# A change to a kernel

A Trainium2 kernel in raw Bass. Each change is traced through the code before it is run; then its result is given, and at the end why.

## The inputs

From the reference program:

~~~python
D_MODEL = 1024
BATCH = 1
SEQ = 1024
DEPTH = 2
N_MIXERS = 2
N_LAYERS_A = (DEPTH + 1) // 2
N_LAYERS_B = DEPTH // 2
D_FF = 4 * D_MODEL
EPS = 1e-6
CHUNK = 128
A_WIDTH = 2 * D_MODEL
A_GROUPS = 8
A_GROUP_DIM = A_WIDTH // A_GROUPS
B_HEADS = 16
B_HEAD_DIM = D_MODEL // B_HEADS
Q_BLOCK = 128
kernel_name = "hybrid_gmlp_stickbreaking_trunk"
_drawn_inputs = setup_inputs
def setup_inputs(seed: int = 0) -> dict:
    key = jax.random.key(seed)
    ks = jax.random.split(key, 16)
    f32 = jnp.float32
    def nrm(k, shape, scale):
        return jax.random.normal(k, shape, f32) * scale
    x = jax.random.normal(ks[0], (BATCH, SEQ, D_MODEL), f32)
    norm_mix_pre = 1.0 + nrm(ks[1], (DEPTH, D_MODEL), 0.02)
    norm_mix_post = 1.0 + nrm(ks[2], (DEPTH, D_MODEL), 0.02)
    norm_ffn_pre = 1.0 + nrm(ks[3], (DEPTH, D_MODEL), 0.02)
    norm_ffn_post = 1.0 + nrm(ks[4], (DEPTH, D_MODEL), 0.02)
    a_w_in = nrm(ks[5], (N_LAYERS_A, D_MODEL, 2 * A_WIDTH), D_MODEL ** -0.5)
    a_v_g = 1.0 + nrm(ks[6], (N_LAYERS_A, A_WIDTH), 0.02)
    a_v_b = nrm(ks[7], (N_LAYERS_A, A_WIDTH), 0.02)
    a_w_s = nrm(ks[8], (N_LAYERS_A, A_GROUPS, CHUNK, CHUNK), CHUNK ** -0.5)
    a_b_s = 1.0 + nrm(ks[9], (N_LAYERS_A, A_GROUPS, CHUNK), 0.01)
    a_w_out = nrm(ks[10], (N_LAYERS_A, A_WIDTH, D_MODEL), A_WIDTH ** -0.5)
    b_w_qkv = nrm(ks[11], (N_LAYERS_B, D_MODEL, 3 * D_MODEL), D_MODEL ** -0.5)
    b_w_out = nrm(ks[12], (N_LAYERS_B, D_MODEL, D_MODEL), D_MODEL ** -0.5)
    mlp_w1 = nrm(ks[13], (DEPTH, D_MODEL, D_FF), D_MODEL ** -0.5)
    mlp_w2 = nrm(ks[14], (DEPTH, D_FF, D_MODEL), D_FF ** -0.5)
    return {"x": x, "norm_mix_pre": norm_mix_pre, "norm_mix_post": norm_mix_post,
            "norm_ffn_pre": norm_ffn_pre, "norm_ffn_post": norm_ffn_post,
            "a_w_in": a_w_in, "a_v_g": a_v_g, "a_v_b": a_v_b, "a_w_s": a_w_s,
            "a_b_s": a_b_s, "a_w_out": a_w_out, "b_w_qkv": b_w_qkv, "b_w_out": b_w_out,
            "mlp_w1": mlp_w1, "mlp_w2": mlp_w2}
def setup_inputs(seed=0):
    import zlib
    import numpy as np
    out = dict(_drawn_inputs(seed))
    spreads = {}
    factors = {'norm_mix_post': 2.898,
     'norm_ffn_pre': 3.342,
     'norm_ffn_post': 10.38,
     'a_v_g': 33.901,
     'a_v_b': 33.476,
     'a_b_s': 49.698}
    for name, (base, spread) in spreads.items():
        noise = np.random.default_rng([zlib.crc32(name.encode()), seed]).standard_normal(out[name].shape)
        drawn = base * np.exp(spread * noise) if base else spread * noise
        out[name] = __import__('jax').numpy.asarray(drawn.astype(out[name].dtype))
    for name, factor in factors.items():
        out[name] = (out[name] * factor).astype(out[name].dtype)
    return out
~~~

## The kernel

This version passes the check below. Parts that the changes do not touch are left out, as marked.

~~~python
from contextlib import ExitStack
import concourse.bass as bass
import concourse.mybir as mybir
from concourse.alu_op_type import AluOpType as ALU
F32, F32R, BF16 = mybir.dt.float32, mybir.dt.float32r, mybir.dt.bfloat16
ACT = mybir.ActivationFunctionType
P = 128
D = 1024
TOK = 1024
NT = TOK // P
KT = D // P
FF = 4 * D
AW = 2 * D
GROUPS = 8
UC = 256
US = KT * UC
HALF = 512
HEADS, HD = 16, 64
# ... lines 19 to 21 left out
PASSES = ((0, 0), (0, 1), (1, 0))
CH_A, CH_M = AW // UC, FF // UC
U_V = 0
U_A = U_V + AW // UC
U_M0 = U_A + 2 * CH_A
U_V2 = U_M0 + 2 * CH_M
U_QK = U_V2 + D // UC
U_O = U_QK + 2 * D // UC
U_M1 = U_O + D // UC
U_END = U_M1 + 2 * CH_M
FI_V = 0
FI_A = FI_V + NT * AW // UC
FI_M0 = FI_A + 4 * CH_A
FI_V2 = FI_M0 + 4 * CH_M
FI_QK = FI_V2 + NT * D // UC
# ... lines 37 to 42 stand in the diff
BI_M0 = BI_A + 4 * CH_A + 16 * (CH_A - 1)
BI_M1 = BI_M0 + 16 * (CH_M - 1)
AI_A, AI_M0, AI_M1 = 0, 4 * CH_A, 4 * CH_A + 4 * CH_M
def wait(eng, sem, value):
# ... lines 47 to 52 stand in the diff
        with eng.Fori(1, n - 1) as i:
            emit(i)
    if n > 1:
        emit(n - 1)
def mix_item(c):
    return BI_A if isinstance(c, int) and c == 0 else c * 20 + (BI_A - 16)
def s_end(c, bi0, per, extra):
    return bi0 if isinstance(c, int) and c < 0 else c * per + (bi0 + extra + 16)
QP = NT // 2
# ... lines 62 to 70 left out
def build(nc, x, g_mix_pre, g_mix_post, g_ffn_pre, g_ffn_post, w_in, v_g, v_b, w_s, b_s, w_aout,
          w_qkv, w_bout, w1, w2, out):
    ctx = ExitStack()
    with ctx:
        def sem(name):
            return ctx.enter_context(nc.semaphore(name))
        place = [-(-nc.sbuf_base // 64) * 64]
        def at(name, shape, dt, offset=None):
            size = 4 if dt != BF16 else 2
            for s in shape[1:]:
                size *= s
            if offset is None:
                offset = place[0]
                place[0] += -(-size // 32) * 32
                assert place[0] <= 229344, (name, place[0])
            return nc.alloc_sbuf_tensor_at(name, shape, dt, offset=offset)
        hT = [at("hT_hi", [P, KT, TOK], F32R), at("hT_lo", [P, KT, TOK], F32R)]
        o_acc = place[0]
        acc = at("acc", [P, NT, D], F32)
        o_a = place[0]
        a_buf = [[at(f"a{b}_{s}", [P, 2, TOK], F32R) for s in ("hi", "lo")] for b in range(2)]
        stage = at("stage", [P, US], F32)
        wt = [[at(f"w{b}_{s}", [P, US], F32R) for s in ("hi", "lo")] for b in range(2)]
        vring = at("vring", [P, 2, NT, UC], F32, o_acc)
        v2ring = [at(f"v2ring{b}", [P, 4, NT, 2, HD], F32R, o_acc + b * 16384) for b in range(2)]
        q_st = [at(f"q_st{b}", [P, TOK], F32R, o_acc + b * 16384) for b in range(2)]
# ... lines 97 to 103 stand in the diff
        wsT = at("wsT", [P, GROUPS, 2, P], F32R)
        rs_bc = at("rs_bc", [P, GROUPS * P], F32)
        bs_bc = at("bs_bc", [P, GROUPS * P], F32)
        relu = [at(f"relu{b}", [P, HALF], F32, o_const + b * 2048) for b in range(2)]
        o_low = at("o_low", [HD, 2, HALF], F32, o_const)
        o_sum = at("o_sum", [P, 2, HALF], F32, o_const + 4096)
        o_scr = place[0]
        xt = [at(f"xt{b}", [P, D], F32) for b in range(4)]
# ... lines 112 to 115 left out
        vst = at("vst", [P, NT, UC], F32, o_scr)
        vn = [at("vn_hi", [P, NT, UC], F32R, o_scr + 8192), at("vn_lo", [P, NT, UC], F32R, o_scr + 16384)]
        ut = at("ut", [P, 4, HALF], F32, o_scr + 24576)
# ... lines 119 to 125 stand in the diff
        ident_bf = at("ident_bf", [P, P], BF16)
        mask_bf = at("mask_bf", [P, P], BF16)
# ... lines 128 to 131 left out
        stats = at("stats", [P, NT, AW // UC, 6], F32, o_mix)
# ... lines 133 to 140 left out
        psum = ctx.enter_context(nc.psum_tensor("psum", [P, 8, HALF], F32))
        z_ps = [psum[:, 2 * b:2 * b + 2, :].rearrange("p a n -> p (a n)") for b in range(2)]
        xres = [nc.dram_tensor(f"x_res{n}", (TOK, D), F32, kind="Internal").ap() for n in range(3)]
        v_dram = nc.dram_tensor("v_gelu", (AW // UC, P, NT * UC), F32, kind="Internal").ap()
# ... lines 145 to 151 left out
        unit_hi = sem("unit_hi")
        unit_ready = sem("unit_ready")
        front_psum = sem("front_psum")
        act_evac = sem("act_evac")
        dve_evac = sem("dve_evac")
        front_hi = sem("front_hi")
        hT_psum = sem("hT_psum")
# ... lines 159 to 164 stand in the diff
        consts = sem("consts")
        eps_set = sem("eps_set")
# ... lines 167 to 170 left out
        x_in = [sem(f"x_in{b}") for b in range(4)]
        g_in = sem("g_in")
        x_out = sem("x_out")
# ... lines 174 to 179 stand in the diff
        v_stats = sem("v_stats")
        v_out = [sem(f"v_out{b}") for b in range(2)]
        v_norm = sem("v_norm")
        v_sqrt = sem("v_sqrt")
        v_in = sem("v_in")
        vn_nat = sem("vn_nat")
        vn_hi = sem("vn_hi")
        vn_lo = sem("vn_lo")
        bb_set = sem("bb_set")
        gate = sem("gate")
        qk_out = [sem(f"qk_out{b}") for b in range(2)]
# ... lines 191 to 196 left out
        rows_set = sem("rows_set")
# ... lines 198 to 207 left out
        block = ctx.enter_context(nc.Block())
        def cols(w, c):
# ... lines 210 to 215 stand in the diff
        def _(sp):
            def unit(n, src, dst):
                wait(sp, unit_ready, n)
                sp.dma_start(dst, src).then_inc(unit_landed, 16)
            def load_x(b, t):
                if t >= 4:
                    if b < 4:
                        sp.wait_ge(pre, 2 * (NT * b + t - 3))
                    if b:
                        sp.wait_ge(x_out, 16 * (NT * (b - 1) + t - 3))
                elif t == 0:
                    wait(sp, pre, 2 * NT * b)
                    wait(sp, x_out, 16 * NT * (b - 1))
                sp.dma_start(xt[t % 4][:], x_from[b][t]).then_inc(x_in[t % 4], 16)
            def load_g(b):
                wait(sp, pre, 2 * NT * min(b, 4))
                if b:
                    g = (g_mix_post, g_ffn_post)[(b - 1) % 2][(b - 1) // 2:(b - 1) // 2 + 1, :]
                    sp.dma_start(gpost[:], g.to_broadcast([P, D])).then_inc(g_in, 16)
                if b < 4:
                    g = (g_mix_pre, g_ffn_pre)[b % 2][b // 2:b // 2 + 1, :]
                    sp.dma_start(gpre[:], g.to_broadcast([P, D])).then_inc(g_in, 16)
# ... lines 238 to 269 stand in the diff
            unit(U_V, cols(w_in, AW // UC), stage_c)
            for t in range(2, 4):
                load_x(0, t)
            boundary(0)
            unit(U_V + 1, cols(w_in, AW // UC + 1), stage_c)
            sp.dma_start(ws_nat[:], w_s.rearrange("g t s -> t g s")).then_inc(ws_in, 16)
            sp.dma_start(bs_bc[:], b_s.rearrange("(o g) t -> o (g t)", o=1).to_broadcast([P, GROUPS * P])).then_inc(vecs, 16)
            with nc.allow_non_contiguous_dma("two vectors of 2048 values"):
                sp.dma_start(vg_c[:], v_g.rearrange("o (c p) -> p (o c)", p=P)).then_inc(vecs, 16)
# ... lines 279 to 285 stand in the diff
            load_g(1)
            unit(U_M0, cols(w1[0], 0), stage_c)
            boundary(1)
            def mlp_rest(u0, layer):
                def load_up(c):
                    unit(u0 + 2 * c - 1, cols(w1[layer], c), stage_c)
                def step(i):
                    load_up(2 * i + 1)
# ... lines 294 to 310 left out
            def load_qk(h, b):
                wait(sp, z_done, h * NT - NT)
# ... lines 313 to 317 left out
            def load_v(h, b):
                wait(sp, av_done, h * GH - GH)
                sp.dma_start(v_st[b][:].rearrange("p t d -> p (t d)").bitcast(F32),
                             v2_dram[bass.ds(h, 1)].rearrange("o p f -> (o p) f").bitcast(F32)).then_inc(vh_in[b], 16)
# ... lines 322 to 350 left out
        def _(pool):
# ... lines 352 to 363 left out
            def lo(n, b):
                pool.wait_ge(unit_hi, n + 1)
                pool.tensor_tensor(wt[b][1][:], stage[:], wt[b][0][:].bitcast(F32), ALU.subtract).then_inc(unit_ready, 1)
# ... lines 367 to 371 left out
            with pool.Fori(1, (U_O + 2) // 2) as i:
                lo(2 * i, 0)
                lo(2 * i + 1, 1)
            def stick_mult(k, r):
# ... lines 376 to 379 left out
                pool.tensor_tensor(brk[m][e][:, c0:c1], brk[m][e][:, c0:c1], stick[m][e][:, c0 + 1:c1 + 1],
                                   ALU.mult).then_inc(a_done, 1)
# ... lines 382 to 388 stand in the diff
        def _(pe):
            def t_item(evac, fi, bank, ub, f, half):
                wait(pe, evac[0], fi - (3 + evac[1]))
                n = 0
                for k in range(KT):
                    for sw, sh in PASSES:
                        mm = pe.matmul(psum[:, bank, :], wt[ub][sw][:, k * UC + f * P:k * UC + (f + 1) * P],
# ... lines 396 to 399 left out
            def n_item(evac, fi, bank, ub, t, before=3, c0=0):
                if before is not None:
                    wait(pe, evac[0], fi - (before + evac[1]))
                n = 0
                for k in range(KT):
                    for sh, sw in PASSES:
                        mm = pe.matmul(psum[:, bank, c0:c0 + UC], hT[sh][:, k, t * P:(t + 1) * P],
                                       wt[ub][sw][:, k * UC:(k + 1) * UC],
# ... lines 408 to 420 stand in the diff
                for q in range(2):
                    wait(pe, hT_done, HB * b + 2 * t + q - 1)
                    for j in range(4):
                        k = 4 * q + j
                        mm = pe.transpose(psum[:, 2 + q, j * P:(j + 1) * P], h_nat[t % 2][:, k * P:(k + 1) * P], ident[:])
                    mm.then_inc(hT_psum, 1)
            def ready(n):
                pe.wait_ge(unit_ready, n + 1)
            ACT_EV, DVE_EV = (act_evac, 0), (dve_evac, FI_V2)
# ... lines 430 to 433 left out
            for t in range(NT):
                pe.wait_ge(hT_done, 2 * t + 2)
                n_item(ACT_EV, FI_V + t, 4 + t // 2, 0, t, None, (t % 2) * UC).then_inc(front_psum, 1)
# ... lines 437 to 439 left out
            for t in range(NT):
                n_item(ACT_EV, FI_V + NT + t, t % 4, 1, t, None if t < 4 else 3).then_inc(front_psum, 1)
                if t == 3:
                    pe.wait_ge(ws_masked, 1)
                    pe.wait_ge(act_evac, FI_V + NT)
                    for q in range(2):
                        for j in range(4):
                            mm = pe.transpose(psum[:, 4 + q, j * P:(j + 1) * P], ws_nat[:, 4 * q + j, :], ident[:])
                        mm.then_inc(back_psum, 1)
            for q in range(2):
                pe.wait_ge(back_evac, q + 1)
                for s in range(2):
                    mm = pe.matmul(psum[:, 6 + q, :], ones[:], wsT[:, 4 * q:4 * q + 4, s, :],
                                   start=(s == 0), stop=(s == 1))
                mm.then_inc(back_psum, 1)
            def n_units(evac, u0, fi0, i):
                for b in range(2):
                    ready(i * 2 + (u0 + b))
                    for t in range(NT):
                        n_item(evac, i * (2 * NT) + (fi0 + NT * b + t), t % 4, b, t).then_inc(front_psum, 1)
            with pe.Fori(1, AW // UC // 2) as i:
                n_units(ACT_EV, U_V, FI_V, i)
            def chunk_phase(u0, fi0, bi0, ai0, c_n, mix, tail, norm=None, gap=0):
                per = 20 if mix else 16
                def mixing(c, j):
                    half, f = j // 2, j % 2
                    bi = mix_item(c) + j
                    if j == 0:
                        pe.wait_ge(vn_lo, c + 1)
                    pe.wait_ge(back_evac, bi - 1)
                    for t in range(4 * half, 4 * half + 4):
                        bank, c0 = 4 + 2 * (j % 2) + (t % 4) // 2, (t % 2) * 2 * P
                        for sv in range(2):
                            mm = pe.matmul(psum[:, bank, c0:c0 + 2 * P], vn[sv][:, t, f * P:(f + 1) * P],
                                           wsT[:, bass.ds(c, 1)].rearrange("p g s n -> p (g s n)"),
                                           start=(sv == 0), stop=(sv == 1))
                    mm.then_inc(back_psum, 1)
                def up(c, first=False):
                    if first and norm is not None:
                        transposes(norm, NT - 2)
                    ready(u0 + 2 * c - (0 if first else 1))
                    if first and norm is not None:
                        pe.wait_ge(hT_done, HB * norm + NT)
                    for half in range(2):
                        if first and norm is not None and half:
                            pe.wait_ge(hT_done, HB * (norm + 1))
                        for f in range(2):
# ... lines 487 to 493 stand in the diff
                def behind_mix(j):
                    return {0: 1, 1: 2, 2: 2}.get(j, 3) if mix else 3
                def down(c, ab):
# ... lines 497 to 505 stand in the diff
                    up(2 * i + 1)
                    if isinstance(i, int) and i == c_n // 2 - 1:
                        return
                    down(2 * i, 0)
                    up(2 * i + 2)
# ... lines 511 to 534 stand in the diff
            for t in range(NT):
                before = 3 if t >= 4 else 1 if t < 2 else None
                n_item(DVE_EV, FI_V2 + NT + t, t % 4, 1, t, before).then_inc(front_psum, 1)
            with pe.Fori(1, D // UC // 2) as i:
                n_units(DVE_EV, U_V2, FI_V2, i)
            with pe.Fori(0, D // UC) as i:
                for b in range(2):
                    ready(i * 2 + (U_QK + b))
# ... lines 543 to 549 stand in the diff
                    pe.wait_ge(qk_in[hb], (i + k // (2 * NT)) * (6 * 16) + 6 * 16)
                wait(pe, brk_done, i * (2 * NT) + (k - 1))
                s = (tb + 1) * P
                for c0 in range(0, s, HALF):
                    c1 = c0 + max(2 * P, min(HALF, s - c0))
                    for n in range(2):
                        mm = pe.matmul(z_ps[zb][:, c0:c1], q_st[hb][:, tb * P:(tb + 1) * P], k_st[hb][n][:, c0:c1],
                                       start=(n == 0), stop=(n == 1 and c1 < s))
                mm = pe.matmul(z_ps[zb][:, s - P:s], ident_bf[:], mask_bf[:], start=False, stop=True)
                mm.then_inc(z_done, 1)
            def to_keys(i, n, g):
# ... lines 561 to 563 left out
                wait(pe, aT_lo, i * (2 * GH) + (gi - 1))
                for p in (2 * g, 2 * g + 1):
                    for e in range(2):
# ... lines 567 to 570 left out
                        mm = pe.transpose(psum[:, 4 + gi % 2, at_col:at_col + P], brk[m][e][:, col:col + P], ident[:])
                mm.then_inc(aT_psum, 1)
            def values(i, n, g):
# ... lines 574 to 576 left out
                if g == 0 and n % 2 == 0:
                    wait(pe, o_add, i * 4 + (n // 2 - 1))
                pe.wait_ge(aT_lo, i * (2 * GH) + (groups_before(n) + g + 1))
                for p in (2 * g, 2 * g + 1):
                    for s in range(2):
                        mm = pe.matmul(psum[:, 6 + m // 2, (m % 2) * 2 * P:(m % 2 + 1) * 2 * P],
                                       v_st[hb][:, 2 * m + 1 - p, :], aT[n % 2][s][:, p * 2 * P:(p + 1) * 2 * P],
                                       start=(p == 0 and s == 0), stop=(p == 2 * m + 1 and s == 1))
                mm.then_inc(av_done, 1)
            def att_step(i):
                first, last = isinstance(i, int) and i == 0, isinstance(i, int) and i == HEADS // 2 - 1
# ... lines 588 to 594 stand in the diff
                        scores(i, 2 * n + 4)
                    here = pair(n) + 1
                    before = 0 if first and n == 0 else pair(n - 1) + 1
                    for g in range(max(here, before)):
                        if g < here:
                            to_keys(i, n, g)
                        if g < before:
# ... lines 602 to 612 left out
            for u in range(D // UC):
                ready(U_O + u)
                last = u == D // UC - 1
                for t in range(NT):
                    before = 3 if not last or t < 2 else 1
                    n_item(DVE_EV, FI_O + u * NT + t, t % (2 if last else 4), u % 2, t, before).then_inc(front_psum, 1)
                    if last and t >= 2:
                        if t == 2:
                            pe.wait_ge(dve_evac, FI_M1 - NT - FI_V2)
                        transposes(3, t - 2)
            pe.wait_ge(dve_evac, FI_M1 - FI_V2)
            chunk_phase(U_M1, FI_M1, BI_M1, AI_M1, CH_M, False, None, norm=3, gap=ACT_GAP)
        @block.scalar
        def _(act):
            def hi(n, b):
                act.wait_ge(unit_landed, n * 16 + 16)
                act.activation(wt[b][0][:], stage[:], ACT.Copy).then_inc(unit_hi, 1)
            def square_m(b, t):
                n = NT * (b - 1) + t
                if b == 3:
                    act.wait_ge(dve_evac, FI_M1 - FI_V2 - NT + t + 1)
                else:
                    act.wait_ge(back_evac, TAIL[b] + 2 * t + 2)
                wait(act, m_sq, n)
                act.wait_ge(x_sq, NT * b + t if b < 4 else NT * 4)
                act.activation(junk[:], acc[:, t, :], ACT.Square, accum_out=ss[:, 0, t:t + 1]).then_inc(m_sq, 1)
                act.wait_ge(m_sq, n + 1)
                act.activation(rt[:, 0, t:t + 1], ss[:, 0, t:t + 1], ACT.Sqrt, bias=eps[:, 0:1], scale=1.0 / D).then_inc(m_rt, 1)
# ... lines 641 to 647 stand in the diff
                if b:
                    act.wait_ge(m_sq, n - NT + 1)
                act.activation(junk[:], xt[t % 4][:], ACT.Square, accum_out=ss[:, 1, t:t + 1]).then_inc(x_sq, 1)
                act.wait_ge(x_sq, n + 1)
                act.activation(rt[:, 1, t:t + 1], ss[:, 1, t:t + 1], ACT.Sqrt, bias=eps[:, 0:1], scale=1.0 / D).then_inc(x_rt, 1)
            def take_hi(b, t):
                for q in range(2):
                    act.wait_ge(hT_psum, HB * b + 2 * t + q + 1)
                    act.activation(hT[0][:, 4 * q:4 * q + 4, t * P:(t + 1) * P],
                                   psum[:, 2 + q, :].rearrange("p (k n) -> p k n", k=4), ACT.Copy).then_inc(front_hi, 1)
            def boundary(b, u_next=None, freed=None):
                for t in range(NT):
# ... lines 660 to 672 stand in the diff
                    take_hi(b, NT - 1)
                    act.wait_ge(*freed)
                    hi(u_next + 1, 1)
# ... lines 676 to 684 left out
            def v_store(u, b):
                act.dma_start(v_dram[bass.ds(u, 1)].rearrange("o p f -> (o p) f"),
                              vring[:, b].rearrange("p t f -> p (t f)")).then_inc(v_out[b], 16)
            for t in range(NT):
                act.wait_ge(front_psum, FI_V + t + (2 if t % 2 == 0 else 1))
# ... lines 690 to 694 left out
            for t in range(NT):
                act.wait_ge(front_psum, FI_V + NT + t + 1)
                act.activation(vring[:, 1, t, :], psum[:, t % 4, 0:UC], ACT.Gelu).then_inc(act_evac, 1)
                if t == 3:
                    for q in range(2):
                        act.wait_ge(back_psum, q + 1)
# ... lines 701 to 721 left out
            def gate_chunk(c, ab):
                if not (isinstance(c, int) and c == 0):
                    act.wait_ge(back_psum, s_end(c - 2, BI_A, 20, 8))
                    hi(c * 2 + U_A, 0)
                wait(act, vn_nat, c + 1)
                if not (isinstance(c, int) and c == 0):
                    act.wait_ge(back_psum, mix_item(c - 1) + 4)
                act.activation(vn[0][:], vst[:], ACT.Copy).then_inc(vn_hi, 1)
                def gelu(j):
                    act.wait_ge(front_psum, c * 4 + (FI_A + j + 1))
                    wait(act, ch_lo, c * 4 + (j - 3))
                    act.activation(ut[:, j, :], psum[:, j, :], ACT.Gelu).then_inc(act_evac, 1)
                def gated_hi(j):
                    act.wait_ge(back_evac, mix_item(c) + (j + 1))
                    act.wait_ge(back_psum, s_end(c - 2, BI_A, 20, 8))
                    act.activation(a_buf[ab][0][:, j % 2, (j // 2) * HALF:(j // 2 + 1) * HALF], ut[:, j, :],
                                   ACT.Copy).then_inc(ch_hi, 1)
                gelu(0)
                gelu(1)
# ... lines 741 to 749 stand in the diff
                    gate_chunk(0, 0)
                gate_chunk(2 * i + 1, 1)
                if not (isinstance(i, int) and i == CH_A // 2 - 1):
                    gate_chunk(2 * i + 2, 0)
            iterate(act, CH_A // 2, gate_step)
            boundary(1, U_M0, (back_psum, BI_M0))
            def mlp(u0, fi0, ai0, bi0, gap=0):
                def chunk(c, ab):
                    if not (isinstance(c, int) and c == 0):
                        act.wait_ge(back_psum, s_end(c - 2, bi0, 16, 0))
# ... lines 760 to 773 stand in the diff
                    chunk(2 * i + 1, 1)
                    if not (isinstance(i, int) and i == CH_M // 2 - 1):
                        chunk(2 * i + 2, 0)
                iterate(act, CH_M // 2, step)
            mlp(U_M0, FI_M0, AI_M0, BI_M0)
            boundary(2, U_V2, (back_psum, BI_M1))
            for u in range(D // UC):
                b = u % 2
                if u >= 2:
                    act.wait_ge(v2_out[b], 64 * (u // 2))
# ... lines 784 to 790 stand in the diff
                for j in range(4):
                    act.dma_start(v2_dram[4 * u + j].bitcast(F32),
                                  v2ring[b][:, j].rearrange("p t s d -> p (t s d)").bitcast(F32)).then_inc(v2_out[b], 16)
            def qk_step(i):
                for b in range(2):
                    if not (isinstance(i, int) and i == 0):
                        act.wait_ge(qk_out[b], i * 32)
                    for j in range(4):
                        act.wait_ge(front_psum, i * 8 + (FI_QK + 4 * b + j + 1))
                        act.activation(a_buf[b][0][:, j % 2, (j // 2) * HALF:(j // 2 + 1) * HALF], psum[:, j, :],
                                       ACT.Copy).then_inc(front_hi, 1)
                    hi(i * 2 + (U_QK + b + 2), b)
                    act.wait_ge(dve_evac, i * 8 + (FI_QK - FI_V2 + 4 * b + 4))
                    for s in range(2):
                        act.dma_start(qk_dram[s].rearrange("(u p) n -> p u n", p=P)[:, bass.ds(4 * i + 2 * b, 2), :].bitcast(F32),
                                      a_buf[b][s][:].bitcast(F32)).then_inc(qk_out[b], 16)
# ... lines 807 to 814 stand in the diff
                act.wait_ge(z_done, i * (2 * NT) + (k + 1))
                wait(act, a_done, i * (2 * NT) + (k - NT + 1))
                act.activation(stick[m][e][:, (1 - e) * P:(2 * m + 2) * P], z_ps[e][:, 0:(tb + 1) * P],
                               ACT.Sigmoid, scale=-SCALE).then_inc(keep_done, 1)
            def break_tile(i, k):
                _, m, e, tb = tile_of(k)
                wait(act, aT_psum, i * (2 * GH) + groups_before(k // 2 - QP + 1))
                act.activation(brk[m][e][:, (1 - e) * P:(2 * m + 2) * P], z_ps[e][:, 0:(tb + 1) * P],
                               ACT.Sigmoid, scale=SCALE).then_inc(brk_done, 1)
            def keys_hi(i, n, g):
                gi, c0 = groups_before(n) + g, P if g == 0 else 0
                act.wait_ge(aT_psum, i * (2 * GH) + (gi + 1))
                wait(act, av_done, i * (2 * GH) + groups_before(n - 1))
                act.activation(aT[n % 2][0][:, g * HALF + c0:(g + 1) * HALF], psum[:, 4 + gi % 2, c0:HALF],
                               ACT.Copy).then_inc(aT_hi, 1)
            def out_low(i, r):
                act.wait_ge(av_done, i * (2 * GH) + groups_before(2 * r + 2))
                wait(act, o_add, i * 4 + (r - 1))
                act.activation(o_low[:, r % 2, :], psum[HD:P, 6 + r % 2, :], ACT.Copy).then_inc(o_lo, 1)
            def out_hi(i, r):
# ... lines 835 to 837 left out
                act.activation(hT[0][h2 * HD:(h2 + 1) * HD, bass.ds(i, 1), g * HALF:(g + 1) * HALF],
                               o_sum[h2 * HD:(h2 + 1) * HD, g:g + 1, :], ACT.Copy).then_inc(o_hi, 1)
            def att_step(i):
                first, last = isinstance(i, int) and i == 0, isinstance(i, int) and i == HEADS // 2 - 1
                if first:
# ... lines 843 to 848 stand in the diff
                        if not (last and n >= 2 * QP - 2):
                            (keep_tile if g % 2 == 0 else break_tile)(i, 2 * n + 4 + g // 2)
# ... lines 851 to 859 left out
            for u in range(2, D // UC):
                act.wait_ge(front_psum, FI_O + (u - 1) * NT)
                hi(U_O + u, u % 2)
            boundary(3, U_M1, (front_psum, FI_M1))
            mlp(U_M1, FI_M1, AI_M1, BI_M1, ACT_GAP)
            boundary(4)
        @block.vector
# ... lines 867 to 881 stand in the diff
                dve.reciprocal(rstd[:, 1, t:t + 1], rt[:, 1, t:t + 1]).then_inc(pre, 1)
                dve.wait_ge(pre, 2 * n + 1)
                if b == 0 and t == 0:
                    dve.wait_ge(g_in, 16)
                wait(dve, hT_psum, HB * b + 2 * t - 2)
                dve.scalar_tensor_tensor(h_nat[t % 2][:], xt[t % 4][:], rstd[:, 1, t:t + 1], gpre[:], ALU.mult, ALU.mult).then_inc(pre, 1)
# ... lines 888 to 942 left out
            def gate_chunk(c, ab):
# ... lines 944 to 960 left out
                for j in range(4):
                    f = j % 2
                    bi = mix_item(c) + j
# ... lines 964 to 981 left out
            def gate_step(i):
                first = isinstance(i, int) and i == 0
# ... lines 984 to 992 left out
            def finish_tail(b):
                bi, per = TAIL[b], 20 if b == 1 else 16
# ... lines 995 to 1000 left out
            def mlp(ai0, bi0, r0):
                def chunk(c, ab):
                    for j in range(4):
                        dst = (slice(None), j % 2, slice((j // 2) * HALF, (j // 2 + 1) * HALF))
                        dve.wait_ge(ch_hi, c * 4 + (ai0 + j + 1))
                        dve.tensor_tensor(relu[j % 2][:], relu[j % 2][:], relu[j % 2][:], ALU.mult).then_inc(relu_sq, 1)
                        dve.wait_ge(relu_sq, c * 4 + (r0 + j + 1))
                        dve.tensor_tensor(a_buf[ab][1][dst], relu[j % 2][:], a_buf[ab][0][dst].bitcast(F32),
                                          ALU.subtract).then_inc(ch_lo, 1)
                def step(i):
                    first = isinstance(i, int) and i == 0
# ... lines 1012 to 1018 left out
                    s_part(2 * i + 1, bi0, 16, 0, False)
                iterate(dve, CH_M // 2, step)
            mlp(AI_M0, BI_M0, 0)
            boundary(2, finish_tail(2))
            for u in range(D // UC):
                b = u % 2
                for t in range(NT):
# ... lines 1026 to 1032 stand in the diff
                    for j in range(4):
                        dst = (slice(None), j % 2, slice((j // 2) * HALF, (j // 2 + 1) * HALF))
                        dve.wait_ge(front_hi, i * 8 + (hi_count[0] + 4 * b + j + 1))
                        ins = dve.tensor_tensor(a_buf[b][1][dst], psum[:, j, :], a_buf[b][0][dst].bitcast(F32), ALU.subtract)
                        ins.then_inc(dve_evac, 1)
            hi_count[0] += 4 * 2 * D // UC
            dve.wait_ge(x_out, 16 * NT * 2)
# ... lines 1040 to 1051 stand in the diff
                row = stick[m][e][:, (1 - e) * P:(2 * m + 2) * P][:, ::-1]
                dve.tensor_tensor_scan(row, row, row, 1.0, ALU.mult, ALU.bypass).then_inc(stick_done, 1)
            def keys_lo(i, n, g):
# ... lines 1055 to 1057 left out
                dve.tensor_tensor(aT[n % 2][1][dst], psum[:, 4 + gi % 2, c0:HALF],
                                  aT[n % 2][0][dst].bitcast(F32), ALU.subtract).then_inc(aT_lo, 1)
            def out_sum(i, r):
# ... lines 1061 to 1063 left out
                wait(dve, o_split, i * 4 + (r - 1))
                dve.tensor_tensor(o_sum[half, g, :], psum[0:HD, 6 + g, :], o_low[:, g, :], ALU.add).then_inc(o_add, 1)
            def out_lo(i, r):
# ... lines 1067 to 1069 left out
                dst = (half, bass.ds(i, 1), slice(g * HALF, (g + 1) * HALF))
                dve.tensor_tensor(hT[1][dst], o_sum[half, g:g + 1, :], hT[0][dst].bitcast(F32),
                                  ALU.subtract).then_inc(o_split, 1)
            def att_step(i):
                first, last = isinstance(i, int) and i == 0, isinstance(i, int) and i == HEADS // 2 - 1
# ... lines 1075 to 1080 stand in the diff
                    for g in range(4):
                        if more and g % 2 == 0:
# ... lines 1083 to 1092 left out
            def o_part(u, t):
                bank = t % (4 if u < D // UC - 1 else 2)
                dve.wait_ge(front_psum, FI_O + u * NT + t + 1)
# ... lines 1096 to 1106 left out
TAIL = {1: BI_A + 20 * (CH_A - 2) + 8, 2: BI_M0 + 16 * (CH_M - 2), 4: BI_M1 + 16 * (CH_M - 2)}
# ... lines 1108 to 1125 left out
~~~

## The check

Each version is built for the chip and then run in the instruction-level simulator with its race detector on. The run must end, and the outputs must be finite and agree with the reference within bounds. A version can fail by a data race, a semaphore race, a deadlock, NaN or inf, wrong values, a read of memory that it has not written, or a refusal by the build. The simulator fills memory that was never written with NaN and refuses most reads of bytes that still belong to an earlier tile.

## Change 1, to the kernel above

~~~diff
--- before.py
+++ after.py
@@ -37,6 +37,7 @@
 FI_O = FI_QK + 4 * 2 * D // UC
 FI_M1 = FI_O + NT * D // UC
 ACT_GAP = FI_M1 - FI_V2
+V2_FIRST = (0, 1, 4, 5, 6, 7, 0, 1)
 HB = 2 * NT
 BI_SET = 0
 BI_A = BI_SET + 4
@@ -47,6 +48,8 @@
     if isinstance(value, int) and value <= 0:
         return
     eng.wait_ge(sem, value)
+def post_steps(b, t):
+    return 3 * NT * (b - 1) - (NT if b > 3 else 0) + (2 if b == 3 else 3) * (t + 1)
 def iterate(eng, n, emit):
     emit(0)
     if n > 2:
@@ -97,7 +100,8 @@
         k_st = [[at(f"k_st{b}{s}", [P, TOK], F32R, o_acc + b * 16384 + 4096 * (s + 1)) for s in range(2)]
                 for b in range(2)]
         v_st = [at(f"v_st{b}", [P, NT, 2 * HD], F32R, o_acc + b * 16384 + 12288) for b in range(2)]
-        brk = [[at(f"brk{m}{e}", [P, (2 * m + 2) * P], F32, o_a + (m * (m + 1) + e * (m + 1)) * 1024)
+        o_brk = [o_a + m * (m + 1) * 1024 for m in range(3)] + [o_a + 16384]
+        brk = [[at(f"brk{m}{e}", [P, (2 * m + 2) * P], F32, o_brk[m] + e * (m + 1) * 1024)
                 for e in range(2)] for m in range(QP)]
         ws_nat = at("ws_nat", [P, GROUPS, P], F32, o_a)
         o_const = place[0]
@@ -119,7 +123,7 @@
         bb = at("bb", [P, 2, P], F32, o_scr + 32768)
         aT = [[at(f"aT{q}_{s}", [P, (4 - q) * HALF], F32R, o_scr + q * 16384 + n * (4 - q) * 2048)
                for n, s in enumerate(("hi", "lo"))] for q in range(2)]
-        o_stick = {0: o_a + 20480 + 8256, 1: o_scr + 28672, 2: o_const + 8192, 3: o_a + 20480}
+        o_stick = {0: o_a + 12288, 1: o_scr + 28672, 2: o_const + 8192, 3: o_a + 16384 + 8192}
         stick = [[at(f"stick{m}{e}", [P, (2 * m + 2) * P + 8], F32, o_stick[m] + e * ((m + 1) * 1024 + 32))
                   for e in range(2)] for m in range(QP)]
         ident = at("ident", [P, P], F32)
@@ -159,6 +163,7 @@
         hT_done = sem("hT_done")
         back_psum = sem("back_psum")
         back_evac = sem("back_evac")
+        tail_first = sem("tail_first")
         ch_hi = sem("ch_hi")
         ch_lo = sem("ch_lo")
         relu_sq = sem("relu_sq")
@@ -174,6 +179,7 @@
         m_sq = sem("m_sq")
         m_rt = sem("m_rt")
         post = sem("post")
+        x_add = sem("x_add")
         x_sq = sem("x_sq")
         x_rt = sem("x_rt")
         pre = sem("pre")
@@ -210,6 +216,11 @@
             return w.rearrange("(k p) f -> p k f", p=P)[:, :, bass.ds(c * UC, UC)]
         def rws(w, c):
             return w.rearrange("(r p) n -> p r n", p=P)[:, bass.ds(c * 2, 2), :]
+        def x_new(eng, b, t):
+            if b == 3:
+                eng.wait_ge(x_add, t + 1)
+            else:
+                eng.wait_ge(post, post_steps(b, t))
         stage_c = stage[:].rearrange("p (k f) -> p k f", k=KT)
         stage_r = stage[:].rearrange("p (r n) -> p r n", r=2)
         @block.sync
@@ -238,32 +249,37 @@
             def boundary(b):
                 for t in range(NT):
                     if b:
-                        wait(sp, post, 3 * (NT * (b - 1) + t + 1))
+                        x_new(sp, b, t)
                         sp.dma_start(x_to[b][t], xt[t % 4][:]).then_inc(x_out, 16)
                     if t + 4 < NT:
                         load_x(b, t + 4)
-            def chunks(u0, c_n, up, up_col, down, scratch_v=False):
-                def load_up(c):
-                    unit(u0 + 2 * c - (0 if isinstance(c, int) and c == 0 else 1), cols(up, c + up_col), stage_c)
-                    if scratch_v:
-                        wait(sp, vn_lo, c)
-                        if isinstance(c, int) and c == 0:
-                            for b in range(2):
-                                wait(sp, v_out[b], 16 * AW // UC // 2)
-                            wait(sp, pre, 2 * NT)
-                            wait(sp, hT_psum, HB)
-                        sp.dma_start(vst[:].rearrange("p t f -> p (t f)"),
-                                     v_dram[bass.ds(c, 1)].rearrange("o p f -> (o p) f")).then_inc(v_in, 16)
+            def gmlp_units():
+                def up(c):
+                    unit(U_A + 2 * c - (0 if isinstance(c, int) and c == 0 else 1), cols(w_in, c), stage_c)
+                def load_v(c):
+                    wait(sp, vn_lo, c)
+                    if isinstance(c, int) and c == 0:
+                        for b in range(2):
+                            wait(sp, v_out[b], 16 * AW // UC // 2)
+                        wait(sp, pre, 2 * NT)
+                        wait(sp, hT_psum, HB)
+                    sp.dma_start(vst[:].rearrange("p t f -> p (t f)"),
+                                 v_dram[bass.ds(c, 1)].rearrange("o p f -> (o p) f")).then_inc(v_in, 16)
                 def step(i):
                     if isinstance(i, int) and i == 0:
-                        load_up(0)
-                    load_up(2 * i + 1)
-                    unit(u0 + 2 + 4 * i, rws(down, 2 * i), stage_r)
-                    if not (isinstance(i, int) and i == c_n // 2 - 1):
-                        load_up(2 * i + 2)
-                        unit(u0 + 4 + 4 * i, rws(down, 2 * i + 1), stage_r)
-                iterate(sp, c_n // 2, step)
-                unit(u0 + 2 * c_n - 1, rws(down, c_n - 1), stage_r)
+                        up(0)
+                        up(1)
+                        load_v(0)
+                    else:
+                        up(2 * i + 1)
+                    load_v(2 * i + 1)
+                    unit(U_A + 2 + 4 * i, rws(w_aout, 2 * i), stage_r)
+                    if not (isinstance(i, int) and i == CH_A // 2 - 1):
+                        up(2 * i + 2)
+                        load_v(2 * i + 2)
+                        unit(U_A + 4 + 4 * i, rws(w_aout, 2 * i + 1), stage_r)
+                iterate(sp, CH_A // 2, step)
+                unit(U_A + 2 * CH_A - 1, rws(w_aout, CH_A - 1), stage_r)
             load_x(0, 0)
             load_g(0)
             load_x(0, 1)
@@ -279,7 +295,7 @@
                 sp.dma_start(vb_c[:], v_b.rearrange("o (c p) -> p (o c)", p=P)).then_inc(vecs, 16)
             with sp.Fori(2, AW // UC) as u:
                 unit(U_V + u, cols(w_in, u + AW // UC), stage_c)
-            chunks(U_A, CH_A, w_in, 0, w_aout, scratch_v=True)
+            gmlp_units()
             wait(sp, ch_lo, AI_A + 4 * CH_A)
             for t in range(4):
                 load_x(1, t)
@@ -382,7 +398,14 @@
             with pool.Fori(0, HEADS // 2) as i:
                 for k in range(2 * NT):
                     stick_mult(k, i * (2 * NT))
-            with pool.Fori((U_O + 2) // 2, U_END // 2) as i:
+            for n in range(U_O + 2, U_M1 + 1):
+                lo(n, n % 2)
+            for t in range(NT):
+                pool.wait_ge(post, post_steps(3, t))
+                pool.wait_ge(x_in[t % 4], 16 * (2 * 3 + t // 4 + 1))
+                pool.tensor_tensor(xt[t % 4][:], acc[:, t, :], xt[t % 4][:], ALU.add).then_inc(x_add, 1)
+            lo(U_M1 + 1, 1)
+            with pool.Fori(U_M1 // 2 + 1, U_END // 2) as i:
                 lo(2 * i, 0)
                 lo(2 * i + 1, 1)
         @block.tensor
@@ -408,13 +431,13 @@
                                        start=(n == 0), stop=(n == 3 * KT - 1))
                         n += 1
                 return mm
-            def s_item(bi, bank, parts, t, n2, read=3):
-                wait(pe, back_evac, bi - read)
-                todo = [(ab, ub, r, sa, sw) for ab, ub in parts for r in range(2) for sa, sw in PASSES]
-                for n, (ab, ub, r, sa, sw) in enumerate(todo):
-                    mm = pe.matmul(psum[:, 4 + bank, :], a_buf[ab][sa][:, r, t * P:(t + 1) * P],
+            def s_chunk(j, ab, ub, start=True, stop=True):
+                t, n2 = j // 2, j % 2
+                for n in range(6):
+                    r, (sa, sw) = n // 3, PASSES[n % 3]
+                    mm = pe.matmul(psum[:, 4 + j % 4, :], a_buf[ab][sa][:, r, t * P:(t + 1) * P],
                                    wt[ub][sw][:, r * D + n2 * HALF:r * D + (n2 + 1) * HALF],
-                                   start=(n == 0), stop=(n == len(todo) - 1))
+                                   start=(start and n == 0), stop=(stop and n == 5))
                 return mm
             def transposes(b, t):
                 pe.wait_ge(pre, 2 * (NT * b + t + 1))
@@ -487,7 +510,7 @@
                             j = 2 * half + f
                             t_item((act_evac, gap), c * 4 + (fi0 + j), j, 0 if first else 1, f, half).then_inc(front_psum, 1)
                             if mix:
-                                for item in ((), (0, 1), (2,), (3,))[j]:
+                                for item in (((), (), (0, 1), (2, 3)) if first else ((), (0, 1), (2,), (3,)))[j]:
                                     mixing(c, item)
                             if first and norm is not None and j == 0:
                                 transposes(norm, NT - 1)
@@ -497,9 +520,8 @@
                     ready(u0 + 2 * c + 2)
                     pe.wait_ge(ch_lo, c * 4 + (ai0 + 4))
                     for j in range(16):
-                        bi = c * per + (bi0 + j + (8 if mix else 0))
-                        mm = s_item(bi, j % 4, [(ab, 0)], j // 2, j % 2, behind_mix(j))
-                        mm.then_inc(back_psum, 1)
+                        wait(pe, back_evac, c * per + (bi0 + j + (8 if mix else 0)) - behind_mix(j))
+                        s_chunk(j, ab, 0).then_inc(back_psum, 1)
                 def step(i):
                     if isinstance(i, int) and i == 0:
                         up(0, first=True)
@@ -511,24 +533,40 @@
                     down(2 * i + 1, 1)
                 iterate(pe, c_n // 2, step)
                 c = c_n - 2
+                def first_chunk(j):
+                    wait(pe, back_evac, c * per + (bi0 + j + (8 if mix else 0)) - behind_mix(j))
+                    return s_chunk(j, 0, 0, stop=False)
+                def second_chunk(j):
+                    s_chunk(j, 1, 1, start=False).then_inc(back_psum, 1)
                 ready(u0 + 2 * c + 2)
+                pe.wait_ge(ch_lo, ai0 + 4 * c_n - 4)
+                for j in range(4):
+                    first_chunk(j)
                 ready(u0 + 2 * c + 3)
                 pe.wait_ge(ch_lo, ai0 + 4 * c_n)
-                for t in range(NT):
-                    for n2 in range(2):
-                        bi = c * per + (bi0 + 2 * t + n2 + (8 if mix else 0))
-                        mm = s_item(bi, (2 * t + n2) % 4, [(0, 0), (1, 1)], t, n2, behind_mix(2 * t + n2))
-                        mm.then_inc(back_psum, 1)
-                    if tail is not None and t >= 2:
+                for j in range(4):
+                    second_chunk(j)
+                for t in range(2, NT - 1):
+                    for j in (2 * t, 2 * t + 1):
+                        first_chunk(j)
+                        second_chunk(j)
+                    if tail is not None:
                         transposes(tail, t - 2)
+                first_chunk(2 * NT - 2)
+                first_chunk(2 * NT - 1).then_inc(tail_first, 1)
+                second_chunk(2 * NT - 2)
+                second_chunk(2 * NT - 1)
+                if tail is not None:
+                    transposes(tail, NT - 3)
             chunk_phase(U_A, FI_A, BI_A, AI_A, CH_A, True, 1)
             chunk_phase(U_M0, FI_M0, BI_M0, AI_M0, CH_M, False, 2, norm=1)
             transposes(2, NT - 2)
             pe.wait_ge(act_evac, FI_V2)
+            pe.wait_ge(back_evac, BI_M1)
             ready(U_V2)
             for t in range(NT):
                 pe.wait_ge(hT_done, 2 * HB + 2 * t + 2)
-                n_item(DVE_EV, FI_V2 + t, t % 2, 0, t, 1).then_inc(front_psum, 1)
+                n_item(DVE_EV, FI_V2 + t, V2_FIRST[t], 0, t, None if t < 6 else 5).then_inc(front_psum, 1)
                 if t == 1:
                     transposes(2, NT - 1)
             ready(U_V2 + 1)
@@ -543,7 +581,6 @@
                     for j in range(4):
                         t_item(DVE_EV, i * 8 + (FI_QK + 4 * b + j), j, b, j % 2, j // 2).then_inc(front_psum, 1)
             pe.wait_ge(dve_evac, FI_O - FI_V2)
-            pe.wait_ge(back_evac, BI_M1)
             def scores(i, k):
                 hb, _, zb, tb = tile_of(k)
                 if tb == 0:
@@ -588,7 +625,7 @@
                 if first:
                     for k in range(4):
                         scores(0, k)
-                    pe.wait_ge(rows_set, 12)
+                    pe.wait_ge(rows_set, 4)
                 for n in range(2 * QP):
                     more = not (last and n >= 2 * QP - 2)
                     if more:
@@ -641,7 +678,7 @@
             def square_x(b, t):
                 n = NT * b + t
                 if b:
-                    act.wait_ge(post, 3 * (n - NT + 1))
+                    x_new(act, b, t)
                 else:
                     act.wait_ge(x_in[t % 4], 16 * (t // 4 + 1))
                 wait(act, x_sq, n)
@@ -660,13 +697,13 @@
                     if b == 3 and t == 0:
                         act.wait_ge(front_psum, FI_O + 3 * NT)
                         hi(u_next, 0)
-                    if b in (1, 2) and t == NT - 1:
-                        act.wait_ge(*freed)
-                        hi(u_next, 0)
                     square_m(b, t)
                     if b < 4:
                         if t >= 2:
                             take_hi(b, t - 2)
+                        if b in (1, 2) and t == NT - 2:
+                            act.wait_ge(tail_first, b)
+                            hi(u_next, 0)
                         square_x(b, t)
                 if b < 4:
                     take_hi(b, NT - 2)
@@ -741,9 +778,14 @@
                 gated_hi(0)
                 gelu(2)
                 gated_hi(1)
+                last = isinstance(c, int) and c == CH_A - 1
+                if last:
+                    act.wait_ge(front_psum, FI_A + 4 * CH_A)
+                    hi(c * 2 + (U_A + 1), 1)
                 gelu(3)
                 gated_hi(2)
-                hi(c * 2 + (U_A + 1), 1)
+                if not last:
+                    hi(c * 2 + (U_A + 1), 1)
                 gated_hi(3)
             def gate_step(i):
                 if isinstance(i, int) and i == 0:
@@ -760,14 +802,14 @@
                         hi(c * 2 + u0, 0)
                     for j in range(4):
                         act.wait_ge(front_psum, c * 4 + (fi0 + j + 1))
+                        if j == 3 and not (isinstance(c, int) and c == 0):
+                            hi(c * 2 + (u0 + 1), 1)
                         wait(act, ch_lo, c * 4 + (ai0 + j - 1))
                         act.activation(relu[j % 2][:], psum[:, j, :], ACT.Relu).then_inc(act_evac, 1)
                         act.wait_ge(act_evac, c * 4 + (fi0 - gap + j + 1))
                         act.wait_ge(back_psum, s_end(c - 2, bi0, 16, 0))
                         act.activation(a_buf[ab][0][:, j % 2, (j // 2) * HALF:(j // 2 + 1) * HALF], relu[j % 2][:],
                                        ACT.Square).then_inc(ch_hi, 1)
-                    if not (isinstance(c, int) and c == 0):
-                        hi(c * 2 + (u0 + 1), 1)
                 def step(i):
                     if isinstance(i, int) and i == 0:
                         chunk(0, 0)
@@ -784,7 +826,7 @@
                 for t in range(NT):
                     act.wait_ge(front_psum, FI_V2 + u * NT + t + 1)
                     act.activation(v2ring[b][:, :, t, 0, :],
-                                   psum[:, t % (4 if u else 2), 0:UC].rearrange("p (h d) -> p h d", h=4),
+                                   psum[:, t % 4 if u else V2_FIRST[t], 0:UC].rearrange("p (h d) -> p h d", h=4),
                                    ACT.Copy).then_inc(front_hi, 1)
                 hi(U_V2 + u + 2, b)
                 act.wait_ge(dve_evac, (u + 1) * NT)
@@ -807,8 +849,7 @@
             qk_step(0)
             with act.Fori(1, D // UC) as i:
                 qk_step(i)
-            for b in range(2):
-                act.wait_ge(qk_out[b], 32 * (2 * D // UC) // 2)
+            act.wait_ge(qk_out[0], 32 * (2 * D // UC) // 2)
             act.wait_ge(x_out, 16 * NT * 2)
             def keep_tile(i, k):
                 _, m, e, tb = tile_of(k)
@@ -843,6 +884,7 @@
                     for k in range(4):
                         keep_tile(0, k)
                         break_tile(0, k)
+                    act.wait_ge(qk_out[1], 32 * (2 * D // UC) // 2)
                 for n in range(2 * QP):
                     out = None if n % 2 == 0 or (first and n == 1) else (i, n // 2 - 1) if n > 1 else (i - 1, 3)
                     for g in range(4):
@@ -867,15 +909,17 @@
         def _(dve):
             def post_norm(b, t):
                 n = NT * (b - 1) + t
+                before = post_steps(b, t - 1)
                 dve.wait_ge(m_rt, n + 1)
                 dve.reciprocal(rstd[:, 0, t:t + 1], rt[:, 0, t:t + 1]).then_inc(post, 1)
-                dve.wait_ge(post, 3 * n + 1)
+                dve.wait_ge(post, before + 1)
                 if t == 0:
                     dve.wait_ge(g_in, 16 * (1 + 2 * (b - 1) + 2) if b < 4 else 16 * 8)
                 dve.scalar_tensor_tensor(acc[:, t, :], acc[:, t, :], rstd[:, 0, t:t + 1], gpost[:], ALU.mult, ALU.mult).then_inc(post, 1)
-                dve.wait_ge(post, 3 * n + 2)
-                dve.wait_ge(x_in[t % 4], 16 * (2 * b + t // 4 + 1))
-                dve.tensor_tensor(xt[t % 4][:], acc[:, t, :], xt[t % 4][:], ALU.add).then_inc(post, 1)
+                if b != 3:
+                    dve.wait_ge(post, before + 2)
+                    dve.wait_ge(x_in[t % 4], 16 * (2 * b + t // 4 + 1))
+                    dve.tensor_tensor(xt[t % 4][:], acc[:, t, :], xt[t % 4][:], ALU.add).then_inc(post, 1)
             def pre_norm(b, t):
                 n = NT * b + t
                 dve.wait_ge(x_rt, n + 1)
@@ -1026,7 +1070,7 @@
                     hi_count[0] += 1
                     dve.wait_ge(front_hi, hi_count[0])
                     dve.tensor_tensor(v2ring[b][:, :, t, 1, :],
-                                      psum[:, t % (4 if u else 2), 0:UC].rearrange("p (h d) -> p h d", h=4),
+                                      psum[:, t % 4 if u else V2_FIRST[t], 0:UC].rearrange("p (h d) -> p h d", h=4),
                                       v2ring[b][:, :, t, 0, :].bitcast(F32), ALU.subtract).then_inc(dve_evac, 1)
             with dve.Fori(0, D // UC) as i:
                 for b in range(2):
@@ -1040,12 +1084,13 @@
             for b in range(2):
                 for s in range(2):
                     dve.memset(aT[b][s][:, 0:P].bitcast(F32), 0.0).then_inc(rows_set, 1)
-            for b in range(2):
-                dve.wait_ge(qk_out[b], 32 * (2 * D // UC) // 2)
-            for m in range(QP):
+            def ones_column(m):
                 for e in range(2):
                     dve.memset(stick[m][e][:, (2 * m + 2) * P:(2 * m + 2) * P + 1], 1.0).then_inc(rows_set, 1)
-            dve.wait_ge(rows_set, 4 + 2 * QP)
+            dve.wait_ge(qk_out[0], 32 * (2 * D // UC) // 2)
+            for m in range(QP - 1):
+                ones_column(m)
+            dve.wait_ge(rows_set, 4 + 2 * (QP - 1))
             def sticks(i, k):
                 _, m, e, tb = tile_of(k)
                 dve.wait_ge(keep_done, i * (2 * NT) + (k + 1))
@@ -1075,6 +1120,9 @@
                 if first:
                     for k in range(4):
                         sticks(0, k)
+                    dve.wait_ge(qk_out[1], 32 * (2 * D // UC) // 2)
+                    ones_column(QP - 1)
+                    dve.wait_ge(rows_set, 4 + 2 * QP)
                 for n in range(2 * QP):
                     more = not (last and n >= 2 * QP - 2)
                     out = None if n % 2 == 0 or (first and n == 1) else (i, n // 2 - 1) if n > 1 else (i - 1, 3)
~~~

### Trace

1. Hunks in order.
 - V2_FIRST: PSUM bank list for the first V2 unit.
 - post_steps: new count for semaphore `post`.
 - o_brk, o_stick: SBUF offsets of brk and stick inside the a_buf region.
 - tail_first, x_add: new semaphores. x_new: wait helper.
 - SP: boundary uses x_new, and gmlp_units replaces chunks (units 8..23, vst loads).
 - Pool: lo(70..72), eight adds into xt for boundary 3, lo(73), then the loop.
 - PE: s_chunk replaces s_item; mixing order for chunk 0; split tail; V2 banks; the back_evac wait moves; rows_set 12 becomes 4.
 - ACT: square_x wait, early hi(u_next), earlier hi in the last gate chunk and in mlp, V2 banks, split qk_out waits.
 - DVE: post_norm without the add for b=3, V2 banks, ones_column split.

2. Constants. U_A=8, U_M0=24, U_V2=56, U_QK=60, U_O=68, U_M1=72, U_END=104; FI_A=64, FI_M0=96, FI_V2=160, FI_O=224; BI_A=4, BI_M0=148, BI_M1=388.

3. `post` counts. b=1 ends at 24, b=2 at 48, b=3 at 48+2*8=64; b=4 starts from 72-8=64. `before = post_steps(b, t - 1)` gives 48 at (3,0) and 64 at (4,0). The counts agree.

4. Pool add. It waits post 48+2(t+1), which covers the scaled acc[:, t], and x_in[t%4] 16*(6+t//4+1), the two loads per slot of each earlier boundary plus its own. Both operands and the output are fp32 in SBUF, so GpSimd may use them. ACT and SP wait x_add t+1. DVE's pre_norm waits x_rt, which follows square_x, so it is ordered too. Can lo(72) in front of the adds block? hi(72) is issued at t==0 of boundary 3, ahead of square_m and square_x, so no cycle. lo numbers run 70, 71, 72, 73, 74..103: complete.

5. SP order. i=0 gives units 8, 9, v(0), v(1), unit 10, unit 11, v(2), unit 12. Unit 9 waits unit_ready 9, which is lo(8) behind hi(8). hi(8) is not inside gate_chunk(0); its line is left out, but gate_chunk(0) begins with vn_nat and only issues hi(9). Unit 10 needs hi(9), after gated_hi(2) of chunk 0, which needs v(0), already loaded. Closed on the printed lines.

6. gate_chunk(7). The new wait is front_psum 96. PE's j=3 item follows mixing(7,2), which needs back_evac 129, meaning item 128, fed by gelu(0). It does not need gelu(3). hi(23) overwrites wt[1], last read by up(7), finished at 96. No cycle. In mlp, hi at j==3 sits behind front_psum c*4+fi0+4, the end of up(c) on wt[1]. Closed. Chunk 0's later mixing needs back_evac 5 and 6, fed by gelu(0) and gelu(1). Closed.

7. Tail accumulation. first_chunk(0..3) open one group in each of banks 4..7, and second_chunk closes the same bank with start=False. The Trainium skill's PSUM page warns against two groups open in one bank and quadrant; here each bank holds one. The waits for phase A, base 132: j=0 and 1 need 131 (items to 130, banks 4 and 5), j=2 and 3 need 132. These cover mixing. Transposes are 0..4, then 5, the same six as before.

8. tail_first. The increment rides on the last matmul of first_chunk(15), and the remaining matmuls read wt[1]. ACT's hi(u_next, 0) waits value b: 1, then 2. ACT has already passed take_hi(b, 4), hence transposes(tail, 4), and square_m(b, 6), so back_evac base+14 exceeds the base+12 that first_chunk(15) needs. No deadlock.

9. V2 banks. back_evac 388 frees banks 4..7, and act_evac 160 frees 0 and 1. t=6 waits dve_evac 1 and t=7 waits 2: the banks of t=0 and t=1. The second unit's t=0 and t=1 wait 7 and 8, covering t=6 and t=7. Banks 2 and 3 are covered by hT_done at t=7. ACT and DVE read the same list. Closed.

10. SBUF offsets, relative to o_a. Each a_buf is 2*1024*4=8192 bytes: a0_hi 0, a0_lo 8192, a1_hi 16384, a1_lo 24576, ending at 32768. `stage` is allocated next, so it occupies 32768..40960. brk: m=0 at 0..2048, m=1 to 6144, m=2 to 12288, m=3 at 16384..24576. stick0 is 12288..14400, below 16384. stick3 starts at 16384+8192=24576; each e takes 1032*4=4128 bytes, so e=1 covers 28704..32832. That is 64 bytes into `stage`. Before the change it started at 20480 and ended at 28736.

11. Are the overlapping bytes touched? Column 1016 of stick[3][1] is byte 32768. The data columns run to 1023, and the ones column 1024 is at byte 32800, which is stage float 8. `dve.memset(stick[m][e][:, (2 * m + 2) * P:(2 * m + 2) * P + 1], 1.0)` with m=3, e=1 writes exactly that. So padding alone does not absorb the overlap.

12. Is that memset ordered against users of stage? Its waits are keep_done for tiles 0..3, and qk_out[1] 128. The last stage user before attention is Pool's lo(69), reading `stage[:]`. ACT issues hi(69), waits dve_evac, then issues the last qk_out[1] DMA; none of these waits unit_ready 70. PE waits ready(69) only in the O phase. So qk_out[1] does not order lo(69).

13. Could keep_done order it through SP's q/k loads? SP's attention lines are left out, so both cases are taken. If SP issues unit(70) before the first q/k load, it has waited unit_ready 70, so lo(69) is ordered, but the DMA of unit 70 into stage is then issued too. The stage data must survive attention until hi(70), and the memset overwrites part of it. If SP issues unit(70) later, nothing printed orders lo(69) before the memset, and Pool's read races DVE's write. Tile 7's later keep_tile write of columns 1016..1023 is behind a_done of the first tiles, hence behind lo(69), but in the first case it also lands in unit 70's bytes. Either placement leaves a fault.

14. Remaining places. rows_set 4 on PE covers the aT memsets. brk0..2 and stick0 lie within a0, freed by qk_out[0]; brk3 lies within a1_hi, behind qk_out[1]. The first scan of stick3 follows ones_column(3) and rows_set 12. No further fault.

15. Weighing. Semaphore counts, banks and deadlock paths close. The one fault is stick3 running 64 bytes into stage, touched by a DVE memset that the printed waits order against neither lo(69) nor a prefetch of unit 70. Explicit offsets give the build no reason to object, and wrong values would only follow the race. The forecast is a data race in SBUF at the start of attention.

Verdict before the run: it fails with a data race (chance of passing: 7 in 100).

### Result

The version failed with a data race.

~~~text
RaceCondition: Single-core race (core 0)
WRITE(stick31_113) without proper synchronization with prior op READ(stage_56) which is Pool instruction #83, but this WRITE is only synchronized with Pool instructions through #82.
Prior Instruction I-724 :  PL TensorTensor wait:S[unit_hi]>=R[Pool_tmp_721] out=[dt.float32r@w1_lo_60_set:[[2048, 128], [1, 2048]]] in=[dt.float32@stage_56_set:[[2048, 128], [1, 2048]], dt.float32@w1_hi_59_set:[[2048, 128], [1, 2048]]] op=AluOpType.subtract  update:S[unit_ready]++1
Current Instruction I-13711 : DVE Memset out=[dt.float32@stick31_113_set+1024:[[1032, 128], [1, 1]]] mode=Const constant=1065353216  update:S[rows_set]++1
~~~

## Trying a fix

Steps 10 to 12 found this: `stick31` is `stick[3][1]`, offset 1024 its ones column, and Pool instruction #83, I-724, is a `lo` reading `stage`. `brk3` plus `stick3` need 16448 bytes. Starting both 64 lower uses the gap behind `stick0`, ending at 32768 without an extra wait.

~~~diff
--- before.py
+++ after.py
@@ -101,5 +101,5 @@
                 for b in range(2)]
         v_st = [at(f"v_st{b}", [P, NT, 2 * HD], F32R, o_acc + b * 16384 + 12288) for b in range(2)]
-        o_brk = [o_a + m * (m + 1) * 1024 for m in range(3)] + [o_a + 16384]
+        o_brk = [o_a + m * (m + 1) * 1024 for m in range(3)] + [o_a + 16384 - 64]
         brk = [[at(f"brk{m}{e}", [P, (2 * m + 2) * P], F32, o_brk[m] + e * (m + 1) * 1024)
                 for e in range(2)] for m in range(QP)]
@@ -124,5 +124,5 @@
         aT = [[at(f"aT{q}_{s}", [P, (4 - q) * HALF], F32R, o_scr + q * 16384 + n * (4 - q) * 2048)
                for n, s in enumerate(("hi", "lo"))] for q in range(2)]
-        o_stick = {0: o_a + 12288, 1: o_scr + 28672, 2: o_const + 8192, 3: o_a + 16384 + 8192}
+        o_stick = {0: o_a + 12288, 1: o_scr + 28672, 2: o_const + 8192, 3: o_a + 16384 + 8192 - 64}
         stick = [[at(f"stick{m}{e}", [P, (2 * m + 2) * P + 8], F32, o_stick[m] + e * ((m + 1) * 1024 + 32))
                   for e in range(2)] for m in range(QP)]
~~~

`brk3` now covers 16320 to 24512 and `stick3` 24512 to 32768, so `stage` is untouched and `stick0`, ending at 14400, stays clear. The first 64 bytes of `brk3` now lie in `a0_lo`; ACT waits for `qk_out[0]` before any attention tile, and `stick3` still waits for `qk_out[1]`. A second fault hidden behind this race, in the later Pool adds or the last MLP, remains possible. Chance of passing: 85 in 100.

The patched version passed the check.

The run confirms that moving `brk[3]` and `stick[3]` down removes the race and exposes no further fault in the check; the patched version was not run on a chip. The patch cures the fault: the memset no longer writes bytes of `stage`, and the semaphores are unchanged. It gives up no part of the change, but the first 64 bytes of `brk[3]` now lie in `a0_lo`.

## Why change 1 failed

The deciding rule comes from the message and the code: a write on one engine to bytes that another engine reads through another tile must be ordered with that read, and a wait on a count orders only what comes before the increments that it counted. Unit 69's load waits on unit_ready 69, and hi(69) precedes the last qk_out[1] DMA, so that semaphore covers lo(68) but not lo(69). Before the change, `stick[3]` ended at 28736 and `stick[0]` at 30848, both short of `stage`.

A chip can be harmed: the Trainium skill's architecture page says engines run in parallel and synchronize only through semaphores. An early memset would put 1.0 minus the high part into `wt[1][1]`. How often that timing occurs was not measured.

The trace in hindsight. The forecast was right. Steps 10 to 12 decided it, and they hold.

Step 13 rested on SP's left-out attention lines. The message settles its fork: had unit 70, which needs unit_ready 70, been loaded ahead of the first q/k loads, DVE would have been ordered after the Pool read. Its remark that tile 7's write is "behind a_done of the first tiles" rests on left-out lines too: keep_tile's own a_done wait has the value 5-8+1 = -2 for i=0 and k=5, the tile with m=3 and e=1, and is skipped, so the order comes through its z_done wait, behind PE waits that are not all printed. Step 6's "fed by gelu(0)" rests on left-out DVE lines. The patched version passed, which agrees with step 14's "No further fault".

To carry over. When buffers are re-placed at explicit offsets over a freed region, add each one's full padded length, including a ones column past the data, and compare the end with the next live allocation. If it overruns, check what orders the neighbour's earlier readers and writers and its next load against the accesses to the shared bytes, and that the neighbour's data is not needed in between.
